# A change to a kernel

A Trainium2 kernel in Tile. Each change is traced through the code before it is run; then its result is given, and at the end why.

## The inputs

From the reference program:

~~~python
D_MODEL = 1024
BATCH = 1
SEQ = 512
DEPTH = 2
GRID_W = 64
CTX_LEN = 256
N_MIXERS = 3
EPS = 1e-6
POOL_WINDOWS = (2, 4, 8, 16)
POOL_GROUPS = 4
POOL_GW = D_MODEL // POOL_GROUPS
HEAD_DIM = 128
N_HEADS = D_MODEL // HEAD_DIM
N_KV_HEADS = N_HEADS // 2
QKV_WIDTH = (N_HEADS + 2 * N_KV_HEADS) * HEAD_DIM
ROPE_BASE = 10000.0
Q_BLOCK = 128
CHUNK = 128
GMLP_HALF = 2 * D_MODEL
GMLP_GROUPS = 8
GMLP_GW = GMLP_HALF // GMLP_GROUPS
D_FF = 4 * D_MODEL
kernel_name = "hybrid_pool_gqa_gmlp_dit_block"
_drawn_inputs = setup_inputs
def setup_inputs(seed: int = 0) -> dict:
    key = jax.random.key(seed)
    ks = jax.random.split(key, 24)
    f32 = jnp.float32
    D = D_MODEL
    nP, nA, nG = n_layers_of(0), n_layers_of(1), n_layers_of(2)
    def nrm(k, shape, s):
        return jax.random.normal(k, shape, f32) * s
    return {
        "x": nrm(ks[0], (BATCH, SEQ, D), 1.0),
        "c": nrm(ks[1], (BATCH, D), 1.0),
        "ctx": nrm(ks[2], (BATCH, CTX_LEN, D), 1.0),
        "c_ctx": nrm(ks[3], (D,), 1.0),
        "ada_w": nrm(ks[4], (DEPTH, D, 6 * D), 0.5 * D ** -0.5),
        "ada_b": nrm(ks[5], (DEPTH, 6 * D), 0.02),
        "norm_g": 1.0 + nrm(ks[6], (DEPTH, 2, D), 0.02),
        "mlp_w1": nrm(ks[7], (DEPTH, D, D_FF), D ** -0.5),
        "mlp_w2": nrm(ks[8], (DEPTH, D_FF, D), D_FF ** -0.5),
        "pool_w": nrm(ks[9], (nP, POOL_GROUPS, POOL_GW, POOL_GW), POOL_GW ** -0.5),
        "pool_scale": 1.0 + nrm(ks[10], (nP, D), 0.02),
        "attn_w_qkv": nrm(ks[11], (nA, D, QKV_WIDTH), D ** -0.5),
        "attn_w_o": nrm(ks[12], (nA, N_HEADS * HEAD_DIM, D), (N_HEADS * HEAD_DIM) ** -0.5),
        "attn_q_g": 1.0 + nrm(ks[13], (nA, HEAD_DIM), 0.02),
        "attn_k_g": 1.0 + nrm(ks[14], (nA, HEAD_DIM), 0.02),
        "gm_w_in": nrm(ks[15], (nG, D, 2 * GMLP_HALF), D ** -0.5),
        "gm_ln_g": 1.0 + nrm(ks[16], (nG, GMLP_HALF), 0.02),
        "gm_ln_b": nrm(ks[17], (nG, GMLP_HALF), 0.02),
        "gm_ws": nrm(ks[18], (nG, GMLP_GROUPS, CHUNK, CHUNK), CHUNK ** -0.5),
        "gm_bs": nrm(ks[19], (nG, GMLP_GROUPS, CHUNK), 0.02),
        "gm_w_out": nrm(ks[20], (nG, GMLP_HALF, D), GMLP_HALF ** -0.5),
        "final_g": 1.0 + nrm(ks[21], (D,), 0.02),
    }
def setup_inputs(seed=0):
    import zlib
    import numpy as np
    out = dict(_drawn_inputs(seed))
    spreads = {}
    factors = {'ctx': 5.938,
     'norm_g': 4.136,
     'pool_scale': 8.0,
     'attn_q_g': 26.809,
     'attn_k_g': 28.134,
     'final_g': 7.471}
    for name, (base, spread) in spreads.items():
        noise = np.random.default_rng([zlib.crc32(name.encode()), seed]).standard_normal(out[name].shape)
        drawn = base * np.exp(spread * noise) if base else spread * noise
        out[name] = __import__('jax').numpy.asarray(drawn.astype(out[name].dtype))
    for name, factor in factors.items():
        out[name] = (out[name] * factor).astype(out[name].dtype)
    return out
~~~

## The kernel

This version passes the check below. Parts that the changes do not touch are left out, as marked.

~~~python
import math
from contextlib import ExitStack
import concourse.bass as bass
import concourse.tile as tile
from concourse import mybir
from concourse._compat import with_exitstack
F32 = mybir.dt.float32
F32R = mybir.dt.float32r
AF = mybir.ActivationFunctionType
ALU = mybir.AluOpType
AX = mybir.AxisListType
P = 128
D = 1024
KT = D // P
SEQ = 512
CTX = 256
T = SEQ + CTX
FF = 4096
CH = 256
NCH = FF // CH
HD = 128
NH = 8
NKV = 4
EPS = 1e-6
WINDOWS = (2, 4, 8, 16)
PAD = 8
PADW = PAD + SEQ + PAD + CTX + PAD
LAT0 = PAD
CTX0 = PAD + SEQ + PAD
GRID_W = 64
PASSES = ((0, 0), (0, 1), (1, 0))
ADA_R = (0, 5, 6, 7, 8, 9, 11)
STRASSEN_FROM = 4
ADA_POOL = (6,)
@with_exitstack
def dit_block_kernel(ctx: ExitStack, tc: tile.TileContext, xT, cols, adab, adaw, w1, w2, wqkv, wo,
                     poolw, gvec, rope, edge, eye, out):
    nc = tc.nc
    act, dve, pool, pe = nc.scalar, nc.vector, nc.gpsimd, nc.tensor
    def sb(stack, name, bufs):
        return stack.enter_context(tc.tile_pool(name=name, bufs=bufs))
    const = sb(ctx, "const", 1)
    big = sb(ctx, "big", 1)
    wp = sb(ctx, "wp", 4)
    ap_ = sb(ctx, "ap", 2)
    rp = sb(ctx, "rp", 2)
    sc = sb(ctx, "sc", 4)
    sm = sb(ctx, "sm", 4)
    mc = sb(ctx, "mc", 5)
    raws = sb(ctx, "raws", 2)
    mm, aux = (ctx.enter_context(tc.tile_pool(name=n, bufs=b, space=bass.MemoryType.PSUM))
               for n, b in (("mm", 2), ("aux", 4)))
    scope = ExitStack()
    praws = sb(scope, "praws", 4)
    pp = sb(scope, "pp", 1)
    accp, rbp = (sb(scope, "ss", 2), "ss"), (rp, "r")
    uid = [0]
    def new(p, shape, dt, tag, bufs=None):
        uid[0] += 1
        kw = {"bufs": bufs} if bufs else {}
        return p.tile(shape, dt, tag=tag, name=f"{tag}{uid[0]}", **kw)
    def ps_mm():
        return new(mm, [P, 1024], F32, "mm")
    def ps_aux():
        return new(aux, [P, 512], F32, "aux")
    def hilo(hi, lo, src, lo_eng=dve):
        act.activation(hi, src, AF.Copy)
        lo_eng.tensor_tensor(lo, src, hi.bitcast(F32), op=ALU.subtract)
    ident = const.tile([P, P], F32, tag="ident", name="ident")
    nc.sync.dma_start(ident, eye)
    pcol = const.tile([P, 8, KT], F32, tag="pcol", name="pcol")
    nc.sync.dma_start(pcol, cols)
    h_lat = big.tile([P, KT, SEQ], F32, tag="h_lat", name="h_lat")
    h_ctx = big.tile([P, KT, CTX], F32, tag="h_ctx", name="h_ctx")
    praw = (praws, [P, 1024], F32, "praw")
    early = []
    for k in range(0, KT, 2):
        nc.sync.dma_start(h_lat[:, k : k + 2], xT[:, k : k + 2, :SEQ])
        nc.sync.dma_start(h_ctx[:, k : k + 2], xT[:, k : k + 2, SEQ:])
        early.append(new(*praw))
        nc.sync.dma_start(early[-1], adaw[0, 2, k // 2])
    bcol = pp.tile([P, 2, 48], F32, tag="bcol", name="bcol")
    nc.sync.dma_start(bcol, adab)
    edges = pp.tile([P, 4, 2, PAD], F32, tag="edges", name="edges")
    nc.sync.dma_start(edges, edge)
    ones = const.tile([P, P], F32, tag="ones", name="ones")
    dve.memset(ones, 1.0)
    ones_r = pp.tile([P, P], F32R, tag="ones_r", name="ones_r")
    act.activation(ones_r, ones, AF.Copy)
    neghalf = const.tile([P, 8], F32, tag="neghalf", name="neghalf")
    pool.memset(neghalf, -0.5)
    mod = [const.tile([P, 48, 2], F32, tag=f"mod{i}", name=f"mod{i}") for i in range(2)]
    am = [[const.tile([P, KT, 2], F32, tag=f"am{i}{j}", name=f"am{i}{j}") for j in range(2)] for i in range(2)]
    gp = const.tile([P, KT, 2], F32, tag="gp", name="gp")
    s_f = const.tile([P, KT, 4], F32, tag="s_f", name="s_f")
    cc = pcol[:, 6:8, :].rearrange("p s k -> p k s")
    th = new(sm, [P, KT, 2], F32, "sm16", 2)
    act.activation(th, cc, AF.Tanh, scale=0.5)
    th2 = new(sm, [P, KT, 2], F32, "sm16", 2)
    dve.scalar_tensor_tensor(th2, th, 1.0, cc, op0=ALU.add, op1=ALU.mult)
    dve.memset(s_f, 0.0)
    dve.tensor_scalar(s_f[:, :, 0::2], th2, 0.5, None, op0=ALU.mult)
    s_rt = new(pp, [P, KT, P], F32R, "s_rt")
    s_z = new(sm, [P, P], F32, "dg", 2)
    dve.memset(s_z, 0.0)
    dve.tensor_copy(s_rt, s_z.unsqueeze(1).to_broadcast([P, KT, P]))
    hilo(s_rt[:, :, 0:4:2], s_rt[:, :, 1:4:2], s_f[:, :, 0::2])
    def load_w(src, lo_eng=dve, ring=None, raw=None):
        t = new(wp, [P, 2, 1024], F32R, "w")
        if raw is None:
            raw = new(*(ring or (raws, [P, 1024], F32, "raw")))
            nc.sync.dma_start(raw, src)
        hilo(t[:, 0], t[:, 1], raw, lo_eng)
        return t
    def a_scale(i, j, k0, k1):
        ns = 1 if i and j else 2
        g = pcol[:, 2 * i + j, k0:k1].unsqueeze(2).to_broadcast([P, k1 - k0, ns])
        s = (1 + 3 * j) * 8
        dve.scalar_tensor_tensor(am[i][j][:, k0:k1, :ns], mod[i][:, s + k0 : s + k1, :ns], 1.0, g, op0=ALU.add, op1=ALU.mult)
    def ada_done(i, b):
        k0 = 4 * (b % 2)
        if b // 2 in (1, 4):
            a_scale(i, b // 2 // 3, k0, k0 + 4)
        if i == 0 and b // 2 == 2:
            g = pcol[:, 4, k0 : k0 + 4].unsqueeze(2).to_broadcast([P, 4, 2])
            dve.tensor_tensor(gp[:, k0 : k0 + 4], mod[0][:, 16 + k0 : 20 + k0], g, op=ALU.mult)
    def ada0_block(b):
        ps = ps_aux()
        if b in ADA_R:
            for u in range(4):
                t = load_w(adaw[0, b, u], pool if b in ADA_POOL else dve, praw, early.pop(0) if early else None)
                for kk in range(2):
                    for x in range(2):
                        pe.matmul(ps[:, :512], s_rt[:, 2 * u + kk], t[:, x, kk * 512 : kk * 512 + 512],
                                  start=u + kk + x == 0, stop=u + kk + x == 5)
        else:
            for u in range(4):
                if early:
                    t = early.pop(0)
                else:
                    t = new(*praw)
                    nc.sync.dma_start(t, adaw[0, b, u])
                for kk in range(2):
                    pe.matmul(ps[:4, :512], s_f[:, 2 * u + kk], t[:, kk * 512 : kk * 512 + 512],
                              start=u + kk == 0, stop=u + kk == 4)
        row = new(sc, [4, 512], F32, "sc")
        act.activation(row, ps[:4, :512], AF.Copy)
        pt = ps_aux()
        for c in range(4):
            pe.transpose(pt[:, 4 * c : 4 * c + 4], row[:, c * P : c * P + P], ident[:4, :4])
        tmp = new(sm, [P, 4, 2], F32, "sm8")
        dve.tensor_reduce(tmp, pt[:, :16].rearrange("p (c s e) -> p c s e", c=4, s=2), axis=AX.X, op=ALU.add)
        bias = bcol[:, 0, 4 * b : 4 * b + 4].unsqueeze(2).to_broadcast([P, 4, 2])
        dve.tensor_tensor(mod[0][:, 4 * b : 4 * b + 4], tmp, bias, op=ALU.add)
        ada_done(0, b)
    def ada1_block(b):
        streams = (0, 1) if b < 4 else (0,)
        acc = new(pp, [P, 2, 512], F32, "acc")
        for u in range(4):
            t = new(*praw)
            nc.sync.dma_start(t, adaw[1, b, u])
            for kk in range(2):
                w = t[:, kk * 512 : kk * 512 + 512]
                kt = 2 * u + kk
                for s in streams:
                    scal = s_f[:, kt, 2 * s : 2 * s + 1]
                    if kt == 0:
                        dve.tensor_scalar(acc[:, s], w, scal, None, op0=ALU.mult)
                    else:
                        dve.scalar_tensor_tensor(acc[:, s], w, scal, acc[:, s], op0=ALU.mult, op1=ALU.add)
        for s in streams:
            r = new(pp, [P, 2, 512], F32R, "acc_r")
            hilo(r[:, 0], r[:, 1], acc[:, s])
            ps = ps_aux()
            pe.matmul(ps, ones_r, r[:, 0], start=True, stop=False)
            pe.matmul(ps, ones_r, r[:, 1], start=False, stop=True)
            dg = new(sc, [P, 4, P], F32, "sc")
            dve.tensor_tensor(dg, ps.rearrange("p (c q) -> p c q", c=4),
                              ident.unsqueeze(1).to_broadcast([P, 4, P]), op=ALU.mult)
            col = new(sm, [P, 4], F32, "sm8")
            dve.tensor_reduce(col, dg, axis=AX.X, op=ALU.add)
            dve.tensor_tensor(mod[1][:, 4 * b : 4 * b + 4, s], col, bcol[:, 1, 4 * b : 4 * b + 4], op=ALU.add)
        ada_done(1, b)
    def hs(k0, k1, c0, n):
        if c0 < SEQ:
            return h_lat[:, k0:k1, c0 : c0 + n]
        return h_ctx[:, k0:k1, c0 - SEQ : c0 - SEQ + n]
    def new_m(name, ctx_too=True):
        parts = [[big.tile([P, KT, SEQ], F32R, tag=t, name=f"{name}_{t}") for t in ("m_hi", "m_lo")]]
        if ctx_too:
            parts.append([[mc.tile([P, 4, CTX], F32R, tag="mc", name=f"{name}_c{x}{i}") for i in range(2)] for x in range(2)])
        return parts
    def ms(m, x, k, c0, n):
        if c0 < SEQ:
            return m[0][x][:, k, c0 : c0 + n]
        k0, k = (k.start // 4, slice(k.start % 4, (k.stop - 1) % 4 + 1)) if isinstance(k, slice) else (k // 4, k % 4)
        return m[1][x][k0][:, k, c0 - SEQ : c0 - SEQ + n]
    def squares(acc, k, w, c0, n, place=None):
        if acc is None:
            acc = new(accp[0], [P, w, n], F32, accp[1]) if place is None else place
            act.activation(acc, hs(k, k + w, c0, n), AF.Square)
        else:
            sq = new(sc, [P, w, n], F32, "sc")
            act.activation(sq, hs(k, k + w, c0, n), AF.Square)
            dve.tensor_tensor(acc, acc, sq, op=ALU.add)
        return acc
    def all_squares(c0, n, place=None, k1=KT):
        acc, w = None, 512 // n if place is None else place.shape[1]
        for k in range(0, k1, w):
            acc = squares(acc, k, w, c0, n, place)
        return acc
    def spread_rstd(n, accs, bank=None):
        m = n // P
        ps, o = (ps_aux(), 256) if bank else (ps_mm(), 512)
        sums = [acc[:, j] for acc in accs for j in range(acc.shape[1])]
# ... lines 216 to 226 left out
        return ps[:, o : o + n]
    def rstd(c0, n, acc=None, place=None, bank=None):
        ps = spread_rstd(n, [all_squares(c0, n) if acc is None else acc], bank)
        rb = new(rbp[0], [P, n], F32, rbp[1]) if place is None else place
        act.activation(rb, ps, AF.Copy)
        return rb
    def modulated(i, j, ranges, m, ctx_eng=dve):
        for k in range(0, KT, 2):
# ... lines 235 to 247 left out
            yield
    def norm_steps(i, j, c0, n, m, acc=None, place=None, bank=None):
        rb = rstd(c0, n, acc, place, bank)
        yield
        yield from modulated(i, j, [(c0, n, rb)], m)
    def step(steps):
        while steps:
            try:
                next(steps[0])
                return
            except StopIteration:
                steps.pop(0)
    def run(*steps):
        steps = list(steps)
        while steps:
            step(steps)
    def add_gated(dt, ps, gate, c0, n):
        s = 0 if c0 < SEQ else 1
        h = hs(dt, dt + 1, c0, n)[:, 0]
        dve.scalar_tensor_tensor(h, ps, gate[:, dt, s : s + 1], h, op0=ALU.mult, op1=ALU.add)
    def blocks_of(ranges):
        for c0, n in ranges:
            while n > 0:
                k = min(n, 512 - c0 % 512)
                yield c0, k
                c0, n = c0 + k, n - k
    def m1_chunk(ws, outs, m, groups):
        n = max(c + n for rs in groups for c, n in rs)
        pss = []
        for _ in range(0, len(ws), 1024 // n):
            ps = ps_mm()
            pss.extend(ps[:, i * n : i * n + n] for i in range(1024 // n))
        for ranges in groups:
            for w, ps in zip(ws, pss):
                for k in range(KT):
                    for wx in range(2):
                        lhs = w[:, wx, k * P : k * P + P]
                        for ax in range(2 - wx):
                            for c0, cn in blocks_of(ranges):
                                pe.matmul(ps[:, c0 : c0 + cn], lhs, ms(m, ax, k, c0, cn),
                                          start=k + wx + ax == 0, stop=k == KT - 1 and wx == 1)
        for a, ps in zip(outs, pss):
            r = new(rp, [P, T], F32, "r")[:, :n]
            act.activation(r, ps, AF.Relu)
            hi = a[:, 0, :n]
            act.activation(hi, r, AF.Square)
            act.activation(r, r, AF.Square)
            dve.tensor_tensor(a[:, 1, :n], r, hi.bitcast(F32), op=ALU.subtract)
    def strassen_inputs(m, xs):
        def quarter(i, j):
            return [m[0][x][:, 4 * i : 4 * i + 4, 256 * j : 256 * j + 256] for x in range(2)]
        def total(dst, a, b, op):
            s, e = (new(mc, [P, 4, 256], F32, "mc") for _ in range(2))
            for o, x, eng in ((s, 0, dve), (e, 1, pool)):
                eng.tensor_tensor(o, a[x].bitcast(F32), b[x].bitcast(F32), op=op)
            dve.tensor_tensor(s, s, e, op=ALU.add)
            hilo(dst[0], dst[1], s)
        b11, b12, b21, b22 = (quarter(i, j) for i in range(2) for j in range(2))
        b7, b6, b1 = ([t[:, x] for x in range(2)] for t in xs)
        sums = ((b7, b21, b22, ALU.add), (b6, b11, b12, ALU.add), (b1, b11, b22, ALU.add),
                (b12, b12, b22, ALU.subtract), (b21, b21, b11, ALU.subtract))
        def steps(todo):
            for x in todo:
                total(*x)
                yield
        return (b22, b12, b21, b11, b7, b6, b1), steps(sums[:1]), steps(sums[1:3]), steps(sums[3:])
    def m1_strassen(raw, inputs, a):
        a11, a12, a21, a22 = (raw[:, i, 512 * j : 512 * j + 512] for i in range(2) for j in range(2))
        spare = new(big, [P, 2, 2, 512], F32R, "h_ctx")
        ps, px, py = ps_mm(), ps_aux(), ps_aux()
        places = [ps[:, i * 256 : i * 256 + 256] for i in range(4)] + [px[:, :256], px[:, 256:], py[:, :256]]
        parts = ((a11, a12, ALU.add, -1), (a11, None, None, 1), (a22, None, None, 1), (a21, a22, ALU.add, -1),
                 (a12, a22, ALU.subtract, 1), (a21, a11, ALU.subtract, 1), (a11, a22, ALU.add, 1))
        for n, ((x, y, op, sign), b, place) in enumerate(zip(parts, inputs, places)):
            w = new(mc, [P, 2, 512], F32R, "mc") if n < 5 else spare[:, n - 5]
            if y is not None:
                t = new(sc, [P, 512], F32, "sc")
                pool.tensor_tensor(t, x, y, op=op)
                x = t
            if sign > 0:
                hilo(w[:, 0], w[:, 1], x)
            else:
                act.activation(w[:, 0], x, AF.Copy, scale=-1.0)
                dve.scalar_tensor_tensor(w[:, 1], x, -1.0, w[:, 0].bitcast(F32), op0=ALU.mult, op1=ALU.subtract)
            for k in range(4):
                for wx in range(2):
                    for ax in range(2 - wx):
                        pe.matmul(place, w[:, wx, k * P : k * P + P], b[ax][:, k], start=k + wx + ax == 0,
                                  stop=k == 3 and wx == 1)
        c = new(mc, [P, 4, 256], F32, "mc")
        q = ps.rearrange("p (q n) -> p q n", q=4)
        t = new(sc, [P, 2, 256], F32, "sc")
        act.activation(t, q[:, 0::3], AF.Copy)
        dve.tensor_tensor(c[:, 1:3], q[:, 1:3], t, op=ALU.subtract)
        for i, o in ((0, 2), (3, 1)):
            dve.tensor_tensor(c[:, i], q[:, o], t[:, i // 3], op=ALU.add)
        dve.tensor_tensor(c[:, 0::3], c[:, 0::3], px.rearrange("p (q n) -> p q n", q=2), op=ALU.add)
        dve.tensor_tensor(c[:, 0::3], c[:, 0::3], py[:, :256].unsqueeze(1).to_broadcast([P, 2, 256]), op=ALU.add)
        act.activation(c, c, AF.Relu)
        r = c.rearrange("p (t j) n -> p t (j n)", t=2)
        hi = a[:, :, 0, :512]
        act.activation(hi, r, AF.Square)
        act.activation(r, r, AF.Square)
        dve.tensor_tensor(a[:, :, 1, :512], r, hi.bitcast(F32), op=ALU.subtract)
    def m2_chunk(ws, a, gate, ranges, side=None, start=(), at=6, each=None):
        blocks = list(blocks_of(ranges))
        for dt in range(KT):
            if side is not None:
                if dt == at:
                    side.extend(start)
                step(side)
            if dt % 4 < 2:
                ps = ps_mm()
                places = [ps[:, c0 % SEQ + i * SEQ : c0 % SEQ + i * SEQ + n] for i, (c0, n) in enumerate(blocks)]
            else:
                places = [ps_aux()[:, :n] for _, n in blocks]
            for t in range(2):
                for wx in range(2):
                    lhs = ws[t][:, wx, dt * P : dt * P + P]
                    for ax in range(2 - wx):
                        for ps, (c0, n) in zip(places, blocks):
                            pe.matmul(ps, lhs, a[:, t, ax, c0 : c0 + n], start=t + wx + ax == 0,
                                      stop=t == 1 and wx == 1)
            for ps, (c0, n) in zip(places, blocks):
                add_gated(dt, ps, gate, c0, n)
            if each:
                each(dt)
    def mlp(i, m, total, last, first=None, between=None, ahead=None, strassen=None):
        gate = mod[i][:, 40:48]
        prev, acts, sides = None, [], []
        for c in range(NCH):
            if not acts:
                several = 2 if first and c == 0 else 1
                acts = [new(ap_, [P, 2, 2, T], F32R, "act") for _ in range(several)]
                if strassen and c >= STRASSEN_FROM:
                    raw = new(fin, [P, 2, 1024], F32, "fin")
                    for t in range(2):
                        nc.sync.dma_start(raw[:, t], w1[i, 2 * c + t])
                    m1_strassen(raw, inputs, acts[0])
                    ws = ()
                else:
                    ws = [load_w(w1[i, 2 * c + t]) for t in range(2 * several)]
                outs = [a[:, t] for a in acts for t in range(2)]
                if not ws:
                    pass
                elif several > 1:
                    m1_chunk(ws, outs, m, first)
                    if strassen:
                        inputs, *sides = strassen_inputs(m, strassen)
                else:
                    for t in range(2):
                        m1_chunk(ws[t : t + 1], outs[t : t + 1], m, [[(0, total)]])
            a = acts.pop(0)
            if between:
                between(c)
            if c == NCH - 1:
                break
            if prev is not None:
                side = [sides.pop(0)] if sides else []
                m2_chunk([load_w(w2[i, 2 * c - 2 + t]) for t in range(2)], prev, gate, [(0, total)], side)
                run(*side)
            prev = a
        wa, wb = ([load_w(w2[i, 2 * c + t]) for t in range(2)] for c in (NCH - 2, NCH - 1))
        (rng, each, after), rest = last[0], last[1:]
        m2_chunk(wa, prev, gate, [rng])
        m2_chunk(wb, a, gate, [rng], each=each)
        side = []
        m2_chunk(wa, prev, gate, [(rest[0][0][0], sum(r[1] for r, _, _ in rest))], side, [after], 2)
        if ahead:
            ahead()
        after = ()
        for n, (rng, each, then) in enumerate(rest):
            m2_chunk(wb, a, gate, [rng], side, after, each=each)
            after = [then]
        run(*side)
        return after
    rbs = [rstd(0, SEQ), rstd(SEQ, CTX)]
    for b in (2, 3, 0, 1):
        ada0_block(b)
    rest = const.tile([P, KT, 2], F32, tag="rest", name="rest")
    for k in (0, 4):
        dve.tensor_tensor(rest[:, k : k + 4], mod[0][:, k : k + 4], mod[0][:, k : k + 4], op=ALU.subtract)
    pw = new(wp, [P, 2, 1024], F32, "w")
    nc.sync.dma_start(pw, poolw.rearrange("p (g n) -> p g n", g=2))
    for b in (4, 5):
        ada0_block(b)
    segs = ((0, 0, SEQ, LAT0), (1, SEQ, CTX, CTX0))
    accs = [None, None]
    for g in range(4):
        win = WINDOWS[g]
        if g < 2:
            buf = new(ap_, [P, 2, 2, PADW], F32, "act")
        else:
            buf = big.tile([P, 4096], F32, tag=("m_hi", "m_lo")[g - 2], name=f"pool{g}")
# ... lines 442 to 454 left out
        places = [None] * 2
# ... lines 456 to 493 left out
    m = new_m("m")
    run(modulated(0, 1, [(0, SEQ, rbs[0]), (SEQ, CTX, rbs[1])], m, pool))
    def between0(c):
        if c == 0:
            ada0_block(10)
            ada0_block(11)
        if 2 <= c < 14:
            ada1_block((0, 2, 1, 3, 4, 5, 6, 7, 8, 9, 10, 11)[c - 2])
    parts = {}
    def lazy_m(name, ctx_too):
        if name not in parts:
            parts[name] = new_m(name, ctx_too)
        return parts[name]
    spot = {}
    def to_attn(c0, n):
        def place():
            if c0 not in spot:
                if c0 == SEQ:
                    spot[c0] = new(mc, [P, 2, 2, n], F32, "mc")
                else:
                    t = new(ap_, [P, 4, 2, n], F32, "act")
                    spot[0], spot[256] = t[:, :2], t[:, 2:]
            return spot[c0]
        def each(dt):
            if dt % 2:
                squares(place()[:, 0] if dt > 1 else None, dt - 1, 2, c0, n, place()[:, 0])
        def after():
            yield from norm_steps(1, 0, c0, n, lazy_m("a", True), place()[:, 0], place()[:, 1, 0])
        return (c0, n), each, after()
    last = [to_attn(SEQ, CTX), to_attn(0, 256), to_attn(256, 256)]
    kws = []
    norm = mlp(0, m, T, last, between=between0, ahead=lambda: kws.extend(load_w(wqkv[u], pool) for u in range(2)))
    am_ = lazy_m("a", True)
    scope.close()
    scope = ExitStack()
    kvp = sb(scope, "kvp", 1)
    accp = rbp = (mc, "mc")
    kk = kvp.tile([P, 2, NKV, T], F32R, tag="k", name="k")
    v = kvp.tile([P, 2, 6, NKV * HD], F32R, tag="v", name="v")
    tabs = big.tile([P, 4, 4, HD], F32, tag="h_ctx", name="tabs")
    scale = HD ** -0.5
    def project(ws, ps, width, tt):
        for k in range(KT):
            u, o = k * width // 1024, k * width % 1024
            for ax in range(2):
                lhs = ms(am_, ax, k, tt * P, P)
                for wx in range(2 - ax):
                    pe.matmul(ps, lhs, ws[u][:, wx, o : o + width], start=k + ax + wx == 0, stop=k == KT - 1 and ax == 1)
    def inv_rms(x, n):
        sq = new(sc, [P, n, HD], F32, "sc")
        act.activation(sq, x, AF.Square)
        ss = new(sm, [P, n], F32, "sm8")
        dve.tensor_reduce(ss, sq, axis=AX.X, op=ALU.add)
        dve.tensor_scalar(ss, ss, 1.0 / HD, EPS, op0=ALU.mult, op1=ALU.add)
        rr = new(sm, [P, n], F32, "rr", 4)
        pool.tensor_tensor(rr, ss, neghalf[:, :n], op=ALU.pow)
        return rr
    def rotated(ps, kind, t0, t, h):
        x = new(sc, [P, t, h, HD], F32, "sc")
        y = new(sc, [P, t, h, HD], F32, "sc")
        cos, sin = (tabs[:, 2 * kind + i, t0 : t0 + t] for i in range(2))
        p = ps.rearrange("p (t h c) -> p t h c", t=t, h=h)
        dve.tensor_tensor(x, p, cos.unsqueeze(2).to_broadcast([P, t, h, HD]), op=ALU.mult)
        for i, o in ((0, 64), (64, 0)):
            dve.tensor_tensor(y[:, :, :, i : i + 64], p[:, :, :, o : o + 64],
                              sin[:, :, i : i + 64].unsqueeze(2).to_broadcast([P, t, h, 64]), op=ALU.mult)
        dve.tensor_tensor(x, x, y, op=ALU.add)
        return x
    def k_tile(ws, tt):
        ps = ps_aux()
        project(ws, ps, NKV * HD, tt)
# ... lines 565 to 572 left out
        dve.tensor_tensor(x, x, rr.unsqueeze(2).to_broadcast([P, NKV, HD]), op=ALU.mult)
# ... lines 574 to 577 left out
        hi, lo = (kk[:, i, :, tt * P : tt * P + P] for i in range(2))
        hilo(hi, lo, pt.rearrange("p (h t) -> p h t", h=NKV))
    def v_tile(ws, tt):
        ps = ps_aux()
        project(ws, ps, NKV * HD, tt)
        hilo(v[:, 0, tt], v[:, 1, tt], ps)
    def q_steps(ws, half, key):
        ps = ps_aux()
        for t in range(2):
# ... lines 587 to 605 left out
        ps = ps_mm()
# ... lines 607 to 621 left out
    def turn(i, st):
        if i % 2 == 0:
            st["pT", i // 2] = new(ap_, [P, 2, 6, 256], F32R, "act")
        pT, pr, qq = st["pT", i // 2], st.pop(i), i % 2
        for b in range(2):
            pt = ps_aux()
            for k in range(3):
                o = (3 * b + k) * P
                pe.transpose(pt[:, k * P : k * P + P], pr[:, o : o + P], ident)
            hi, lo = (pT[:, x, 3 * b : 3 * b + 3, qq * P : qq * P + P] for x in range(2))
            hilo(hi, lo, pt[:, : 3 * P].rearrange("p (k q) -> p k q", k=3))
    def values(g, j, st):
        if j == 0:
            st["o"] = new(mc, [P, 2, 2, 256], F32R, "mc")
        o, pT = st["o"], st.pop(("pT", j))
        po = ps_aux()
        for px in range(2):
            for k in range(6):
                for vx in range(2 - px):
                    pe.matmul(po[:, :256], v[:, vx, k, g * HD : g * HD + HD], pT[:, px, k],
                              start=k + vx + px == 0, stop=k == 5 and px == 1)
        hilo(o[:, 0, j], o[:, 1, j], po[:, :256])
    def out_steps(half, o, ws, after):
        c0 = half * 256
        for dt in range(KT):
# ... lines 647 to 658 left out
    def to_mlp(c0, n):
        return norm_steps(1, 1, c0, n, lazy_m("m2", False), bank=c0 > 0)
    TILES = (4, 5, 0, 1, 2, 3)
    ws = kws + [load_w(wqkv[u], (dve, pool)[u % 2]) for u in range(2, 4)]
# ... lines 663 to 666 left out
    gk = const.tile([P, HD], F32, tag="gk", name="gk")
    nc.sync.dma_start(gk, gvec[:, 2])
    for x in (2, 3, 0, 1):
        pool.tensor_tensor(tabs[:, x], angles[:, x % 2], grow[:, x].unsqueeze(1).to_broadcast([P, 4, HD]), op=ALU.mult)
    def q_fill(g, ws):
        return [q_steps(ws, half, (g, half)) for half in range(2)]
    qs = {}
# ... lines 674 to 679 left out
        for _ in range(1 + 2 * (n > 0)):
            step(norm)
    run(ks[4])
    prev = ks[5]
    fill = q_fill(0, [load_w(wqkv[8 + u], pool) for u in range(2)])
    ws = []
# ... lines 686 to 690 left out
        prev = fill[n]
# ... lines 692 to 699 left out
    for n in range(8 * NKV):
        g, half, i = n // 8, n // 4 % 2, n % 4
        if i == 0 and half == 0 and g + 1 < NKV:
            fill = q_fill(g + 1, [load_w(wqkv[8 + 2 * (g + 1) + u], pool) for u in range(2)])
        if 0 < n < 8 * NKV - 1:
            scores((n + 1) // 8, (n + 1) // 4 % 2, (n + 1) % 4, st)
        if i < 2 or g == NKV - 1:
            step(late)
            step(late)
        elif i == 2:
            step(fill[:1])
            step(fill[:1])
        if i == 1 and n > 1:
            run(*prev)
        if half == 0 and i == 1:
            wos = [load_w(wo[2 * g + j], (dve, pool)[j]) for j in range(2)]
        if pend:
            pend.pop()()
        turn(i, st)
        def pair_done(g=g, half=half, i=i, ws=wos):
            values(g, i // 2, st)
            if i == 3:
                late.append(out_steps(half, st["o"], ws, to_mlp if g == NKV - 1 else None))
        if i % 2:
            pend.append(pair_done)
        if i == 3:
            prev, fill = fill[:1], fill[1:]
    pend.pop()()
    run(*late)
    scope.close()
    scope = ExitStack()
    accp, rbp = (sb(scope, "ss", 2), "ss"), (rp, "r")
    fin = sb(scope, "fin", 2)
    xsp = sb(scope, "xs", 1)
    xs = [xsp.tile([P, 2, 4, 256], F32R, tag=f"xs{i}", name=f"xs{i}") for i in range(3)]
    def finish(c0, n):
        got = {}
        def each(dt):
            if dt == 0:
                got["t"] = new(fin, [P, KT, n], F32, "fin")
            got["acc"] = squares(got.get("acc"), dt, 1, c0, n)
        def after():
            rb, t, eng = spread_rstd(n, [got["acc"]]), got["t"], dve
            for k in range(KT):
                act.activation(t[:, k], hs(k, k + 1, c0, n)[:, 0], AF.Copy, scale=pcol[:, 5, k : k + 1])
            if c0 == 0:
                src, rb, eng = rb, new(rp, [P, n], F32, "r"), pool
                act.activation(rb, src, AF.Copy)
            for k in range(0, KT, 2):
                eng.tensor_tensor(t[:, k : k + 2], t[:, k : k + 2], rb.unsqueeze(1).to_broadcast([P, 2, n]), op=ALU.mult)
                nc.sync.dma_start(out[:, k : k + 2, c0 : c0 + n], t[:, k : k + 2])
                yield
        return (c0, n), each, after()
    run(*mlp(1, lazy_m("m2", False), SEQ, [finish(0, 256), finish(256, 256)], first=[[(0, 256)], [(256, 256)]], strassen=xs))
    scope.close()
def _col(a):
    import numpy as np
    a = np.asarray(a)
    return np.moveaxis(a.reshape(a.shape[:-1] + (a.shape[-1] // P, P)), -1, 0)
def _halves(a):
    return a.reshape(a.shape[:-1] + (-1, 2, 2, 32)).swapaxes(-3, -2).reshape(a.shape)
def arrays_of(inputs):
    import numpy as np
    x, ctx = np.asarray(inputs["x"])[0], np.asarray(inputs["ctx"])[0]
    xt = np.concatenate([x, ctx], 0).T.reshape(KT, P, T).transpose(1, 0, 2)
    ng = np.asarray(inputs["norm_g"])
    cols = np.stack([ng[0, 0], ng[0, 1], ng[1, 0], ng[1, 1], np.asarray(inputs["pool_scale"])[0],
                     np.asarray(inputs["final_g"]), np.asarray(inputs["c"])[0], np.asarray(inputs["c_ctx"])])
    adaw = np.asarray(inputs["ada_w"]).reshape(2, 4, 2, P, 12, 512).transpose(0, 4, 1, 3, 2, 5).reshape(2, 12, 4, P, 1024)
    w1 = np.asarray(inputs["mlp_w1"]).reshape(2, KT, P, FF // P, P).transpose(0, 3, 2, 1, 4).reshape(2, FF // P, P, D)
    w2 = np.asarray(inputs["mlp_w2"]).reshape(2, FF // P, P, D)
    wq = np.asarray(inputs["attn_w_qkv"])[0]
    wq = np.concatenate([_halves(wq[:, : D + 512]), wq[:, D + 512 :]], 1)
    units = []
    for o, width in [(D, 512), (D + 512, 512)] + [(256 * g, 256) for g in range(NKV)]:
        n = 1024 // width
        w = wq[:, o : o + width].reshape(KT // n, n, P, width).transpose(0, 2, 1, 3)
        units.extend(w.reshape(KT // n, P, 1024))
    wg = np.stack(units)
    wo = np.asarray(inputs["attn_w_o"])[0].reshape(NH, HD, D)
    pw = np.asarray(inputs["pool_w"])[0].reshape(4, 2, P, 256).transpose(2, 0, 1, 3).reshape(P, 2048)
    qg, kg = (_halves(np.asarray(inputs[n])[0]) for n in ("attn_q_g", "attn_k_g"))
    gvec = np.broadcast_to(np.stack([qg, np.roll(qg, 64), kg, np.roll(kg, 64)]), (P, 4, HD))
    half = HD // 2
# ... lines 784 to 796 left out
    got = [xt, _col(cols), _col(inputs["ada_b"]), adaw, w1, w2, wg, wo, pw, gvec, rope, edge, np.eye(P, dtype=f)]
    return [np.ascontiguousarray(a, dtype=f) for a in got]
def kernel(**inputs):
# ... lines 800 to 804 left out
    for i, a in enumerate(arrays_of(inputs)):
        named[f"in_{i}_dram"] = a
        args.append(nc.dram_tensor(f"in_{i}_dram", a.shape, F32, kind="ExternalInput").ap())
    args.append(nc.dram_tensor("out_0_dram", (P, KT, SEQ), F32, kind="ExternalOutput").ap())
# ... lines 809 to 811 left out
    got = np.asarray(r.results[0]["out_0_dram"])
    return np.ascontiguousarray(got.transpose(2, 1, 0).reshape(1, SEQ, D))
~~~

## The check

Each version is built for the chip and then run in the instruction-level simulator with its race detector on. The run must end, and the outputs must be finite and agree with the reference within bounds. A version can fail by a data race, a semaphore race, a deadlock, NaN or inf, wrong values, a read of memory that it has not written, or a refusal by the build. The simulator fills memory that was never written with NaN and refuses most reads of bytes that still belong to an earlier tile. Tile gives a tile its slot at its first write; tiles of one tag take their slots in the order in which the code first writes them, while other ready work may be reordered; a deadlock over slots is found when the kernel is built.

## Change 1, to the kernel above

~~~diff
--- before.py
+++ after.py
@@ -30,7 +30,8 @@
 GRID_W = 64
 PASSES = ((0, 0), (0, 1), (1, 0))
 ADA_R = (0, 5, 6, 7, 8, 9, 11)
-STRASSEN_FROM = 4
+STRASSEN_FROM = (5, 4)
+W2E = 5
 ADA_POOL = (6,)
 @with_exitstack
 def dit_block_kernel(ctx: ExitStack, tc: tile.TileContext, xT, cols, adab, adaw, w1, w2, wqkv, wo,
@@ -73,6 +74,7 @@
     h_lat = big.tile([P, KT, SEQ], F32, tag="h_lat", name="h_lat")
     h_ctx = big.tile([P, KT, CTX], F32, tag="h_ctx", name="h_ctx")
     praw = (praws, [P, 1024], F32, "praw")
+    ada_acc = None
     early = []
     for k in range(0, KT, 2):
         nc.sync.dma_start(h_lat[:, k : k + 2], xT[:, k : k + 2, :SEQ])
@@ -155,7 +157,7 @@
         ada_done(0, b)
     def ada1_block(b):
         streams = (0, 1) if b < 4 else (0,)
-        acc = new(pp, [P, 2, 512], F32, "acc")
+        acc = ada_acc
         for u in range(4):
             t = new(*praw)
             nc.sync.dma_start(t, adaw[1, b, u])
@@ -169,11 +171,11 @@
                     else:
                         dve.scalar_tensor_tensor(acc[:, s], w, scal, acc[:, s], op0=ALU.mult, op1=ALU.add)
         for s in streams:
-            r = new(pp, [P, 2, 512], F32R, "acc_r")
-            hilo(r[:, 0], r[:, 1], acc[:, s])
+            r = [new(sc, [P, 512], F32R, "sc") for _ in range(2)]
+            hilo(r[0], r[1], acc[:, s])
             ps = ps_aux()
-            pe.matmul(ps, ones_r, r[:, 0], start=True, stop=False)
-            pe.matmul(ps, ones_r, r[:, 1], start=False, stop=True)
+            for x in range(2):
+                pe.matmul(ps, ones_r, r[x], start=x == 0, stop=x == 1)
             dg = new(sc, [P, 4, P], F32, "sc")
             dve.tensor_tensor(dg, ps.rearrange("p (c q) -> p c q", c=4),
                               ident.unsqueeze(1).to_broadcast([P, 4, P]), op=ALU.mult)
@@ -293,11 +295,11 @@
             act.activation(hi, r, AF.Square)
             act.activation(r, r, AF.Square)
             dve.tensor_tensor(a[:, 1, :n], r, hi.bitcast(F32), op=ALU.subtract)
-    def strassen_inputs(m, xs):
+    def strassen_inputs(m, xs, tmp, cuts):
         def quarter(i, j):
             return [m[0][x][:, 4 * i : 4 * i + 4, 256 * j : 256 * j + 256] for x in range(2)]
         def total(dst, a, b, op):
-            s, e = (new(mc, [P, 4, 256], F32, "mc") for _ in range(2))
+            s, e = (new(tmp[0], [P, 4, 256], F32, tmp[1]) for _ in range(2))
             for o, x, eng in ((s, 0, dve), (e, 1, pool)):
                 eng.tensor_tensor(o, a[x].bitcast(F32), b[x].bitcast(F32), op=op)
             dve.tensor_tensor(s, s, e, op=ALU.add)
@@ -310,45 +312,61 @@
             for x in todo:
                 total(*x)
                 yield
-        return (b22, b12, b21, b11, b7, b6, b1), steps(sums[:1]), steps(sums[1:3]), steps(sums[3:])
-    def m1_strassen(raw, inputs, a):
+        return (b22, b12, b21, b11, b7, b6, b1), [steps(sums[i:j]) for i, j in zip((0,) + cuts, cuts + (5,))]
+    def m1_strassen(raw, inputs, a, op, m=None):
+        op = op()
         a11, a12, a21, a22 = (raw[:, i, 512 * j : 512 * j + 512] for i in range(2) for j in range(2))
-        spare = new(big, [P, 2, 2, 512], F32R, "h_ctx")
         ps, px, py = ps_mm(), ps_aux(), ps_aux()
         places = [ps[:, i * 256 : i * 256 + 256] for i in range(4)] + [px[:, :256], px[:, 256:], py[:, :256]]
-        parts = ((a11, a12, ALU.add, -1), (a11, None, None, 1), (a22, None, None, 1), (a21, a22, ALU.add, -1),
-                 (a12, a22, ALU.subtract, 1), (a21, a11, ALU.subtract, 1), (a11, a22, ALU.add, 1))
-        for n, ((x, y, op, sign), b, place) in enumerate(zip(parts, inputs, places)):
-            w = new(mc, [P, 2, 512], F32R, "mc") if n < 5 else spare[:, n - 5]
+        parts = [(a11, a12, ALU.add, -1), (a11, None, None, 1), (a22, None, None, 1), (a21, a22, ALU.add, -1),
+                 (a12, a22, ALU.subtract, 1), (a21, a11, ALU.subtract, 1), (a11, a22, ALU.add, 1)]
+        if m:
+            parts += [(a12, None, None, 1), (a21, None, None, 1)]
+        got = []
+        for n, (x, y, how, sign) in enumerate(parts):
+            w = op(n)
+            got.append(w)
             if y is not None:
                 t = new(sc, [P, 512], F32, "sc")
-                pool.tensor_tensor(t, x, y, op=op)
+                pool.tensor_tensor(t, x, y, op=how)
                 x = t
             if sign > 0:
                 hilo(w[:, 0], w[:, 1], x)
             else:
                 act.activation(w[:, 0], x, AF.Copy, scale=-1.0)
                 dve.scalar_tensor_tensor(w[:, 1], x, -1.0, w[:, 0].bitcast(F32), op0=ALU.mult, op1=ALU.subtract)
-            for k in range(4):
-                for wx in range(2):
-                    for ax in range(2 - wx):
-                        pe.matmul(place, w[:, wx, k * P : k * P + P], b[ax][:, k], start=k + wx + ax == 0,
-                                  stop=k == 3 and wx == 1)
-        c = new(mc, [P, 4, 256], F32, "mc")
+            if n < 7:
+                for k in range(4):
+                    for wx in range(2):
+                        for ax in range(2 - wx):
+                            pe.matmul(places[n], w[:, wx, k * P : k * P + P], inputs[n][ax][:, k],
+                                      start=k + wx + ax == 0, stop=k == 3 and wx == 1)
         q = ps.rearrange("p (q n) -> p q n", q=4)
         t = new(sc, [P, 2, 256], F32, "sc")
         act.activation(t, q[:, 0::3], AF.Copy)
-        dve.tensor_tensor(c[:, 1:3], q[:, 1:3], t, op=ALU.subtract)
-        for i, o in ((0, 2), (3, 1)):
-            dve.tensor_tensor(c[:, i], q[:, o], t[:, i // 3], op=ALU.add)
-        dve.tensor_tensor(c[:, 0::3], c[:, 0::3], px.rearrange("p (q n) -> p q n", q=2), op=ALU.add)
-        dve.tensor_tensor(c[:, 0::3], c[:, 0::3], py[:, :256].unsqueeze(1).to_broadcast([P, 2, 256]), op=ALU.add)
-        act.activation(c, c, AF.Relu)
-        r = c.rearrange("p (t j) n -> p t (j n)", t=2)
-        hi = a[:, :, 0, :512]
-        act.activation(hi, r, AF.Square)
-        act.activation(r, r, AF.Square)
-        dve.tensor_tensor(a[:, :, 1, :512], r, hi.bitcast(F32), op=ALU.subtract)
+        c, d = (new(rp, [P, T], F32, "r")[:, :512].rearrange("p (q n) -> p q n", q=2) for _ in range(2))
+        dve.tensor_tensor(c, q[:, 1:3], t, op=ALU.subtract)
+        for i in range(2):
+            dve.tensor_tensor(d[:, i], q[:, 2 - i], t[:, i], op=ALU.add)
+        dve.tensor_tensor(d, d, px.rearrange("p (q n) -> p q n", q=2), op=ALU.add)
+        dve.tensor_tensor(d, d, py[:, :256].unsqueeze(1).to_broadcast([P, 2, 256]), op=ALU.add)
+        blocks = a.rearrange("p t x (b n) -> p (t x b) n", n=256)
+        todo = [(c, c, 1, 5), (d, d, 0, 7)]
+        if m:
+            pc = ps_aux()
+            for t, ws in enumerate(((got[1], got[7]), (got[8], got[2]))):
+                for k in range(KT):
+                    for wx in range(2):
+                        for ax in range(2 - wx):
+                            pe.matmul(pc[:, t * 256 : t * 256 + 256], ws[k // 4][:, wx, k % 4 * P : k % 4 * P + P],
+                                      ms(m, ax, k, SEQ, CTX), start=k + wx + ax == 0, stop=k == KT - 1 and wx == 1)
+            todo.append((new(sc, [P, 2, 256], F32, "sc"), pc.rearrange("p (q n) -> p q n", q=2), 2, 6))
+        for r, src, o, stride in todo:
+            hi, lo = (blocks[:, o + x : o + x + stride + 1 : stride] for x in (0, 3))
+            act.activation(r, src, AF.Relu)
+            act.activation(hi, r, AF.Square)
+            act.activation(r, r, AF.Square)
+            dve.tensor_tensor(lo, r, hi.bitcast(F32), op=ALU.subtract)
     def m2_chunk(ws, a, gate, ranges, side=None, start=(), at=6, each=None):
         blocks = list(blocks_of(ranges))
         for dt in range(KT):
@@ -376,14 +394,17 @@
         gate = mod[i][:, 40:48]
         prev, acts, sides = None, [], []
         for c in range(NCH):
+            w2s = ()
+            if prev is not None and W2E <= c < NCH - 1:
+                w2s = [load_w(w2[i, 2 * c - 2 + t]) for t in range(2)]
             if not acts:
                 several = 2 if first and c == 0 else 1
                 acts = [new(ap_, [P, 2, 2, T], F32R, "act") for _ in range(several)]
-                if strassen and c >= STRASSEN_FROM:
-                    raw = new(fin, [P, 2, 1024], F32, "fin")
+                if strassen and c > 1 and c >= strassen[0]:
+                    raw = strassen[2]()
                     for t in range(2):
                         nc.sync.dma_start(raw[:, t], w1[i, 2 * c + t])
-                    m1_strassen(raw, inputs, acts[0])
+                    m1_strassen(raw, inputs, acts[0], strassen[3], m if total > SEQ else None)
                     ws = ()
                 else:
                     ws = [load_w(w1[i, 2 * c + t]) for t in range(2 * several)]
@@ -392,8 +413,6 @@
                     pass
                 elif several > 1:
                     m1_chunk(ws, outs, m, first)
-                    if strassen:
-                        inputs, *sides = strassen_inputs(m, strassen)
                 else:
                     for t in range(2):
                         m1_chunk(ws[t : t + 1], outs[t : t + 1], m, [[(0, total)]])
@@ -402,9 +421,12 @@
                 between(c)
             if c == NCH - 1:
                 break
+            if strassen and c == 1:
+                strassen = strassen(m)
+                inputs, sides = strassen[1]
             if prev is not None:
                 side = [sides.pop(0)] if sides else []
-                m2_chunk([load_w(w2[i, 2 * c - 2 + t]) for t in range(2)], prev, gate, [(0, total)], side)
+                m2_chunk(w2s or [load_w(w2[i, 2 * c - 2 + t]) for t in range(2)], prev, gate, [(0, total)], side)
                 run(*side)
             prev = a
         wa, wb = ([load_w(w2[i, 2 * c + t]) for t in range(2)] for c in (NCH - 2, NCH - 1))
@@ -522,7 +544,30 @@
         return (c0, n), each, after()
     last = [to_attn(SEQ, CTX), to_attn(0, 256), to_attn(256, 256)]
     kws = []
-    norm = mlp(0, m, T, last, between=between0, ahead=lambda: kws.extend(load_w(wqkv[u], pool) for u in range(2)))
+    def strassen0(m):
+        nonlocal scope, ones_r, bcol, praw, ada_acc
+        scope.close()
+        scope = ExitStack()
+        xsp, opp, rawp = sb(scope, "xs", 1), sb(scope, "op", 3), sb(scope, "pair", 1)
+        xs = [xsp.tile([P, 2, 4, 256], F32R, tag=f"xs{i}", name=f"xs0{i}") for i in range(3)]
+        ones_r = xsp.tile([P, P], F32R, tag="ones_r", name="ones_r0")
+        act.activation(ones_r, ones, AF.Copy)
+        bcol = xsp.tile([P, 2, 48], F32, tag="bcol", name="bcol0")
+        nc.sync.dma_start(bcol, adab)
+        praw = (raws, [P, 1024], F32, "raw")
+        ada_acc = new(mc, [P, 2, 512], F32, "mc")
+        def op():
+            got = {}
+            def tile_of(n):
+                for key, pair in (("a", (1, 2)), ("b", (7, 8))):
+                    if n in pair:
+                        if key not in got:
+                            got[key] = new(wp, [P, 2, 2, 512], F32R, "w")
+                        return got[key][:, n - pair[0]]
+                return new(opp, [P, 2, 512], F32R, "op")
+            return tile_of
+        return STRASSEN_FROM[0], strassen_inputs(m, xs, (opp, "op"), (0, 1, 3)), lambda: new(rawp, [P, 2, 1024], F32, "pair"), op
+    norm = mlp(0, m, T, last, between=between0, strassen=strassen0, ahead=lambda: kws.extend(load_w(wqkv[u], pool) for u in range(2)))
     am_ = lazy_m("a", True)
     scope.close()
     scope = ExitStack()
@@ -731,7 +776,12 @@
     accp, rbp = (sb(scope, "ss", 2), "ss"), (rp, "r")
     fin = sb(scope, "fin", 2)
     xsp = sb(scope, "xs", 1)
-    xs = [xsp.tile([P, 2, 4, 256], F32R, tag=f"xs{i}", name=f"xs{i}") for i in range(3)]
+    def strassen1(m):
+        def op():
+            spare = new(big, [P, 2, 2, 512], F32R, "h_ctx")
+            return lambda n: new(mc, [P, 2, 512], F32R, "mc") if n < 5 else spare[:, n - 5]
+        xs = [xsp.tile([P, 2, 4, 256], F32R, tag=f"xs{i}", name=f"xs{i}") for i in range(3)]
+        return STRASSEN_FROM[1], strassen_inputs(m, xs, (mc, "mc"), (1, 3)), lambda: new(fin, [P, 2, 1024], F32, "fin"), op
     def finish(c0, n):
         got = {}
         def each(dt):
@@ -750,7 +800,7 @@
                 nc.sync.dma_start(out[:, k : k + 2, c0 : c0 + n], t[:, k : k + 2])
                 yield
         return (c0, n), each, after()
-    run(*mlp(1, lazy_m("m2", False), SEQ, [finish(0, 256), finish(256, 256)], first=[[(0, 256)], [(256, 256)]], strassen=xs))
+    run(*mlp(1, lazy_m("m2", False), SEQ, [finish(0, 256), finish(256, 256)], first=[[(0, 256)], [(256, 256)]], strassen=strassen1))
     scope.close()
 def _col(a):
     import numpy as np
~~~

### Trace

1. The hunks in order:
- Constants: `STRASSEN_FROM` becomes `(5, 4)`, and `W2E = 5` is new.
- `ada_acc = None` is added, and `ada1_block` takes `acc` from it.
- `ada1_block`: `r` becomes two `sc` tiles.
- `strassen_inputs`: temporaries come from `tmp`, and the sides are split by `cuts`.
- `m1_strassen`: operand tiles come from `op`. Two more parts and a ctx product in `pc` are added. Results go to two `rp` tiles plus one `sc` tile and are written through `blocks`.
- `mlp`: early `w2s` loads, and `strassen(m)` is called at c == 1.
- `strassen0`: closes the scope, opens `xs`, `op` and `pair`, and rebinds `ones_r`, `bcol`, `praw` and `ada_acc`.
- `strassen1`: layer 1's old choices, wrapped.

2. Names. `nonlocal scope, ones_r, bcol, praw, ada_acc` needs all five bound in the kernel function, and they are. `ada1_block` reads them at call time; its first call is at c = 2, after `strassen0` at c = 1. `ones_r` is written by `act.activation(ones_r, ones, AF.Copy)` and `bcol` by a DMA of `adab`. `ada_acc` is first written at kt == 0 for each stream that is then read. In the return of `strassen0` the lambda body ends at the comma, so the tuple has four members and `strassen[3]` is `op`. Every name has a writer.

3. Is anything of the closed scope still wanted? `s_rt` is used only by `ada0_block`, whose last calls are at c == 0. `early` is drained long before. `accp` still names the closed `ss` pool. `squares` touches it only when `place is None`, and `to_attn` passes `place()[:, 0]` every time; `rstd` gets both `acc` and `place`. Part of `spread_rstd` is left out, so its temporaries are not seen. The visible users are clear.

4. Does the in-place change of `m` come too early? Layer 0 has cuts (0, 1, 3), giving slices (0,0), (0,1), (1,3), (3,5), popped at c = 1, 2, 3, 4. The last side overwrites b12 and b21 inside `m2_chunk` at c = 4. The last ordinary `m1_chunk` is also c = 4 and stands before it; c = 5 is the first Strassen chunk. Layer 1 has cuts (1, 3), giving three sides at c = 1, 2, 3, with Strassen from 4. An empty generator ends in `step` by `StopIteration`. The ctx product reads `m[1]`, which no sum touches, so the order holds.

5. Arithmetic of the result. Before: c1 = q1−q0, c2 = q2−q3, c0 = q2+q0, c3 = q1+q3, with px and py added to c0 and c3. Now c = (q1−q0, q2−q3), and d[0] = q[2]+t[0], d[1] = q[1]+t[1], then px and py. The values are equal.

6. Placement. `blocks` has index 6t+3x+b, and the merge is regular because T = 768 is whole.
- c: hi 1:7:5 gives 1, 6, meaning (t0,b1) and (t1,b0); lo is 4, 9.
- d: hi 0:8:7 gives 0, 7; lo is 3, 10.
- ctx: hi 2:9:6 gives 2, 8; lo is 5, 11.
Across them, all 12 blocks are written once in layer 0. Layer 1 leaves the b = 2 blocks unwritten, but its `m2_chunk` reads only columns 0:512. No read of unwritten bytes follows.

7. The ctx weights: part 1 is a11, 2 is a22, 7 is a12, 8 is a21, all with sign +1. For t = 0 the pair is (got[1], got[7]), so k 0..3 use a11 and 4..7 use a12. For t = 1 it is (got[8], got[2]). The lhs offset `k % 4 * P` stays in 512. At k = 7, wx = 1 the stop is set. The two groups in `pc` share a bank, and the second start clears bits after the first group has ended. The Trainium skill's PSUM page says such a start clears bits and leaves data, so the first half survives.

8. Slots of `w` (4). At c = 5 `w2s` takes two, then pair "a" at n = 1 and pair "b" at n = 7: four live. The next two first writes come at c = 6, after `m2_chunk` of c = 5 and the ctx matmuls in code, so each predecessor can finish. At c = 15 no `w2s` is loaded; a and b, then wa and wb follow. Each pair tile is [P,2,2,512], 8192 bytes, equal to a `w` slot. No cycle forms.

9. Slots of `mc` (5). The four ctx tiles of `m` plus `ada_acc` fill all five. Does any other `mc` tile get written before one frees? Layer 0's temporaries use `opp`, and its results use `rp`. The next is `spot[SEQ]` in the last chunks, after `ada_acc`'s last use at c = 13. The four tiles of "a" follow m's last read at c = 15. That gives 1 + 4 = 5, which fits.

10. Smaller rings. `op` (3): sums take s and e; parts 0, 3, 4, 5, 6 take one each, and each is finished by its own matmuls. `pair` (1): the last read is part 8 before the next chunk's DMA. `raw` (2): each tile is consumed at once. `r` (2): c and d are written in that order and both are consumed inside the function. `sc` (4): `ada1_block` holds r[0], r[1] and dg. `aux` (4): px, py, pc. None asks for a slot held by later code.

11. Space. The new scope is 3×8192 + 512 + 384 + 3×4096 + 8192 = 45952 bytes. The base, as far as printed: big 57344, wp 32768, ap 2×12672 = 25344, rp 6144, sc 8192, mc 20480, raws 8192, together 158464; const and sm are about 4.6 KB. The sum is near 209000 against about 212,800, so within 5 KiB. The attention scope settles it in bytes: `kk` 2·4·768·4 = 24576 and `v` 2·6·512·4 = 24576 give 49152 over the same base pools, 3200 more than 45952. That scope builds already, and both are opened last on the stack.

12. Engines. `pool.tensor_tensor(t, x, y, op=how)` reads `raw` in SBUF. The DVE instructions take one PSUM input each: q with t, px with d, py with d. Is a whole tile legal in `hilo(r[0], r[1], ...)`? Whole tiles already take `rearrange` and `unsqueeze` and are passed as operands; the `bitcast` of one is the only new form, and nothing printed refuses it. The two `sc` halves are [P,512], legal as moving operands.

13. `ada_acc` is reused across blocks: ScalarE and VectorE read it in `hilo`, then DVE rewrites it. It is one tile, so the recorded accesses order them. `scope.close()` in mid-`mlp` hands bytes from `praws`, `pp` and `ss` to `xs`, `op` and `pair`; the pools go through the same release tracking as the later closes.

14. Precision. Layer 0 now uses Strassen on the latent columns before an attention with large `attn_q_g` and `attn_k_g`. Each operand is still split into hi and lo, and each sum is fp32. The added error is a small multiple of fp32 rounding, though a sharp softmax magnifies it. This cannot be bounded from the code alone.

15. Weighing. No fault was found in order, slots, indices or space. The riskiest new access is the in-place b12/b21 update of `m` in layer 0, closed by cuts `(0, 1, 3)` against `STRASSEN_FROM[0]` = 5. What remains is rounding through the sharp softmax, and the unseen lines of `spread_rstd`. The forecast is a pass.

Verdict before the run: it passes the check (chance of passing: 83 in 100).

### Result

The version passed the check.

## Why change 1 passed

A near version was refused by the build:

~~~text
ValueError: Not enough space for pool "pair" with 8 kb per partition, max_allocated=0 in MemoryType.SB. There was 3.1875 kb per partition left
  Pool allocated at kernel.py:41
  line 856, in kernel: dit_block_kernel(tc, *args)
~~~

From that version to this one:

~~~diff
--- before.py
+++ after.py
@@ -32,4 +32,5 @@
 ADA_R = (0, 5, 6, 7, 8, 9, 11)
 STRASSEN_FROM = (5, 4)
+W2E = 5
 ADA_POOL = (6,)
 @with_exitstack
@@ -394,4 +395,7 @@
         prev, acts, sides = None, [], []
         for c in range(NCH):
+            w2s = ()
+            if prev is not None and W2E <= c < NCH - 1:
+                w2s = [load_w(w2[i, 2 * c - 2 + t]) for t in range(2)]
             if not acts:
                 several = 2 if first and c == 0 else 1
@@ -423,5 +427,5 @@
             if prev is not None:
                 side = [sides.pop(0)] if sides else []
-                m2_chunk([load_w(w2[i, 2 * c - 2 + t]) for t in range(2)], prev, gate, [(0, total)], side)
+                m2_chunk(w2s or [load_w(w2[i, 2 * c - 2 + t]) for t in range(2)], prev, gate, [(0, total)], side)
                 run(*side)
             prev = a
@@ -545,5 +549,5 @@
         scope.close()
         scope = ExitStack()
-        xsp, opp, rawp = sb(scope, "xs", 1), sb(scope, "op", 5), sb(scope, "pair", 1)
+        xsp, opp, rawp = sb(scope, "xs", 1), sb(scope, "op", 3), sb(scope, "pair", 1)
         xs = [xsp.tile([P, 2, 4, 256], F32R, tag=f"xs{i}", name=f"xs0{i}") for i in range(3)]
         ones_r = xsp.tile([P, P], F32R, tag="ones_r", name="ones_r0")
~~~

The place where the near version ran out is the scope that `strassen0` opens in the middle of layer 0, beside the base pools. It holds `xs` (3 × 8192 bytes), `ones_r` (512), `bcol` (384), `op` and `pair` (8192). An `op` tile, `[P, 4, 256]` or `[P, 2, 512]` in four-byte elements, is 4096 bytes.

With `sb(scope, "op", 5)` the build had 3.1875 KiB (3264 bytes) left when `pair` asked for 8 KiB, so it was 4928 bytes short. The message states the space rule. `sb(scope, "op", 3)` gives back 2 × 4096 = 8192 bytes. `pair` then fits and 3264 bytes remain. The scope is 45952 bytes, 3200 below the 49152 of `kk` and `v`, whose scope the earlier passing kernel already built.

Three slots are enough by the code. `total` needs `s` and `e` together. In `m1_strassen` only parts 0, 3, 4, 5 and 6 use `op`, and each one's last reader is its own matmul group. The operands that the ctx product reads later sit in the `wp` pair tiles, tag `w`.

Those pairs share four `w` slots with the early `w2s`: two plus two. `m2_chunk` finishes with `w2s` before the next trip's loads, so the ring turns. The near version's message shows nothing about `W2E`; its build stopped at space.

The trace in hindsight. The forecast was right. Step 11 decided it, by the comparison with the attention scope: 49152 against 45952 holds on recount, and so do the 158464 bytes of the listed base pools. Its "about 4.6 KB" for `const` and `sm` was an estimate. Taking about 212,800 bytes as the limit, the message implies about 5,100 bytes outside the listed pools and a total of about 209,500 rather than "near 209000". The conclusion does not depend on it.

Steps 4, 6, 8, 9 and 10 hold on recount. Step 3 left `spread_rstd` open, step 13 took release tracking at `scope.close()` without a quoted line, and step 14 left the rounding open. The pass settles all three for this build and these inputs in the simulator; a chip run is not run.

To carry over. When a kernel swaps one pool scope for another midway, add the new pools in bytes and compare them with a scope that already builds over the same base pools. Then count how many tiles of each tag are live together before trusting a smaller `bufs`.
